# A change to a kernel

A Trainium2 kernel in Tile. Each change is traced through the code before it is run; then its result is given, and at the end why.

## The inputs

From the reference program:

~~~python
D_MODEL = 2048
BATCH = 1
SEQ = 256
DEPTH = 1
GRID_W = 64
CTX_LEN = 256
D_CONV = 2048
CONV_WIDTH = 31
D_RNN = 2048
RNN_BLOCKS = 16
RNN_BW = D_RNN // RNN_BLOCKS
SHORT_CONV = 4
LRU_C = 8.0
EPS = 1e-6
SPLITS = [D_CONV, 2 * D_CONV, 3 * D_CONV, 3 * D_CONV + D_RNN, 3 * D_CONV + 2 * D_RNN,
          3 * D_CONV + 2 * D_RNN + D_MODEL]
D_IN = 3 * D_CONV + 2 * D_RNN + 2 * D_MODEL
RX0 = 3 * D_CONV
RX1 = RX0 + D_RNN
kernel_name = "hybrid_conformer_rglru_dit_block"
_drawn_inputs = setup_inputs
def setup_inputs(seed: int = 0) -> dict:
    key = jax.random.key(seed)
    ks = jax.random.split(key, 24)
    f32 = jnp.float32
    nrm = lambda k, shape, s: jax.random.normal(k, shape, f32) * s
    a0 = jax.random.uniform(ks[20], (DEPTH, 2, D_RNN), f32, 0.9, 0.999)
    s0 = a0 ** (1.0 / LRU_C)
    return {
        "x": nrm(ks[0], (BATCH, SEQ, D_MODEL), 1.0),
        "c": nrm(ks[1], (BATCH, D_MODEL), 1.0),
        "ctx": nrm(ks[2], (BATCH, CTX_LEN, D_MODEL), 1.0),
        "c_ctx": nrm(ks[3], (D_MODEL,), 1.0),
        "w_ada": nrm(ks[4], (DEPTH, D_MODEL, 3 * D_MODEL), 0.5 * D_MODEL ** -0.5),
        "b_ada": nrm(ks[5], (DEPTH, 3 * D_MODEL), 0.01),
        "norm_g": 1.0 + nrm(ks[6], (DEPTH, D_MODEL), 0.05),
        "w_in": nrm(ks[7], (DEPTH, D_MODEL, D_IN), D_MODEL ** -0.5),
        "b_in": nrm(ks[8], (DEPTH, D_IN), 0.01),
        "conv_dw": nrm(ks[9], (DEPTH, CONV_WIDTH, D_CONV), CONV_WIDTH ** -0.5),
        "conv_dw_b": nrm(ks[10], (DEPTH, D_CONV), 0.01),
        "conv_ln_g": 1.0 + nrm(ks[11], (DEPTH, D_CONV), 0.05),
        "conv_ln_b": nrm(ks[12], (DEPTH, D_CONV), 0.01),
        "w_conv_out": nrm(ks[13], (DEPTH, D_CONV, D_MODEL), D_CONV ** -0.5),
        "rnn_conv": nrm(ks[14], (DEPTH, 2, SHORT_CONV, D_RNN), SHORT_CONV ** -0.5),
        "rnn_conv_b": nrm(ks[15], (DEPTH, 2, D_RNN), 0.01),
        "rnn_w_r": nrm(ks[16], (DEPTH, 2, RNN_BLOCKS, RNN_BW, RNN_BW), RNN_BW ** -0.5),
        "rnn_b_r": nrm(ks[17], (DEPTH, 2, D_RNN), 0.01),
        "rnn_w_i": nrm(ks[18], (DEPTH, 2, RNN_BLOCKS, RNN_BW, RNN_BW), RNN_BW ** -0.5),
        "rnn_b_i": nrm(ks[19], (DEPTH, 2, D_RNN), 0.01),
        "rnn_lam": jnp.log(s0) - jnp.log1p(-s0),
        "w_rnn_out": nrm(ks[21], (DEPTH, D_RNN, D_MODEL), D_RNN ** -0.5),
        "w_o": nrm(ks[22], (DEPTH, D_MODEL, D_MODEL), D_MODEL ** -0.5),
        "final_g": 1.0 + nrm(ks[23], (D_MODEL,), 0.05),
    }
def setup_inputs(seed=0):
    import zlib
    import numpy as np
    out = dict(_drawn_inputs(seed))
    spreads = {}
    factors = {'b_ada': 4.516,
     'norm_g': 3.827,
     'b_in': 6.527,
     'conv_dw_b': 8.0,
     'conv_ln_g': 8.0,
     'conv_ln_b': 61.501,
     'rnn_conv_b': 7.09,
     'rnn_b_r': 64.0,
     'rnn_b_i': 51.813}
    for name, (base, spread) in spreads.items():
        noise = np.random.default_rng([zlib.crc32(name.encode()), seed]).standard_normal(out[name].shape)
        drawn = base * np.exp(spread * noise) if base else spread * noise
        out[name] = __import__('jax').numpy.asarray(drawn.astype(out[name].dtype))
    for name, factor in factors.items():
        out[name] = (out[name] * factor).astype(out[name].dtype)
    return out
~~~

## The kernel

This version passes the check below.

~~~python
from collections import deque
from contextlib import ExitStack
import concourse.bass as bass
import concourse.tile as tile
from concourse import mybir
from concourse._compat import with_exitstack
F32 = mybir.dt.float32
F32R = mybir.dt.float32r
AF = mybir.ActivationFunctionType
ALU = mybir.AluOpType
PSUM = bass.MemoryType.PSUM
ADD, MUL, SUB = ALU.add, ALU.mult, ALU.subtract
P = 128
KT = 16
T = 256
GW = 64
CW = 31
NEARLY = 7
XRB = 4
EPS = 1e-6
BUD_XR, BUD_ZR, BUD_R, BUD, BUD_LN = 8.5, 2.8, 3.0, 3.0, 2.6
HSB = 2
SG = 4
BA, BG, BZC, BXR, BZR, BGC, BGR = 0, 16, 32, 48, 64, 80, 96
_PCOLS = {}
_n = 0
for _name, _w in (("b_in", 112), ("b_ada", 96), ("norm_g", 32), ("dw", KT * CW), ("dwb", KT), ("lng", KT),
                  ("lnb", KT), ("rconv", 2 * 4 * KT), ("rcb", 2 * KT), ("br", 2 * KT), ("bi", 2 * KT),
                  ("lam", 2 * KT), ("ident", P), ("sel", 2), ("cc", 2 * KT)):
    _PCOLS[_name] = (_n, _w)
    _n += _w
NPAR = _n
OUT = (2, P, 2048)
XZ = []
for _m in range(KT):
    if NEARLY + _m < KT:
        XZ.append(BXR + NEARLY + _m)
    XZ.append(BZR + _m)
def block_order():
    seq = [("in", b) for b in XZ]
    for m in range(KT):
        seq += [("in", BA + m), ("in", BG + m)]
    seq += [("in", BZC + m) for m in range(KT)]
    seq += [("in", BGR + m) for m in range(KT)]
    seq += [("rnn", m) for m in range(KT)]
    seq += [("in", BGC + m) for m in range(KT)]
    seq += [("conv", m) for m in range(KT)]
    seq += [("o", m) for m in range(KT)]
    return seq
@with_exitstack
def block_kernel(ctx, tc, xcat, xtok, fgrow, par, wada, wearly, wall, wgate, out):
    nc = tc.nc
    V, A, PE, SP = nc.vector, nc.scalar, nc.tensor, nc.sync
    const = ctx.enter_context(tc.tile_pool(name="const", bufs=1))
    wraw_p = ctx.enter_context(tc.tile_pool(name="wraw", bufs=4))
    whl_p = ctx.enter_context(tc.tile_pool(name="whl", bufs=4))
    ps = ctx.enter_context(tc.tile_pool(name="ps", bufs=NEARLY, space=PSUM))
    def psum(name):
        return ps.tile([P, 512], F32, tag="b", name=name)
    pt = const.tile([P, NPAR], F32, name="pt")
    SP.dma_start(out=pt, in_=par)
    def pc(name, i, n=1):
        a, w = _PCOLS[name]
        return pt[:, a + i:a + i + n]
    def pall(name):
        a, w = _PCOLS[name]
        return pt[:, a:a + w]
    ones = const.tile([P, P], F32, name="ones")
    V.memset(ones, 1.0 / 2048.0)
    sel4 = const.tile([P, P], F32, name="sel4")
    V.memset(sel4, 0.0)
    for q in range(4):
        V.memset(sel4[32 * q:32 * q + 1, :], 1.0)
    epst = const.tile([P, 1], F32, name="epst")
    V.memset(epst, EPS)
    csil = const.tile([P, KT, 32], F32, name="csil")
    V.memset(csil, 0.0)
    A.activation(out=csil[:, :, 0:2], in_=pall("cc").rearrange("p (k v) -> p k v", v=2), func=AF.Silu)
    sh2 = const.tile([P, KT, 2], F32, name="sh2")
    sc2 = const.tile([P, KT, 2], F32, name="sc2")
    gth = const.tile([P, KT], F32, name="gth")
    hbin = const.tile([P, 112], F32, name="hbin")
    V.tensor_scalar(out=hbin, in0=pall("b_in"), scalar1=0.5, scalar2=None, op0=MUL)
    hdw = pall("dw")
    V.tensor_scalar(out=hdw, in0=hdw, scalar1=0.5, scalar2=None, op0=MUL)
    hbr = const.tile([P, 2 * KT], F32, name="hbr")
    V.tensor_scalar(out=hbr, in0=pall("br"), scalar1=0.5, scalar2=None, op0=MUL)
    hbi = const.tile([P, 2 * KT], F32, name="hbi")
    V.tensor_scalar(out=hbi, in0=pall("bi"), scalar1=0.5, scalar2=None, op0=MUL)
    m4sp = const.tile([P, 2 * KT], F32, name="m4sp")
    p2sp = const.tile([P, 2 * KT], F32, name="p2sp")
    sp_a = const.tile([P, 2 * KT], F32, name="sp_a")
    sp_b = const.tile([P, 2 * KT], F32, name="sp_b")
    sp_c = const.tile([P, 2 * KT], F32, name="sp_c")
    def softplus():
        lam = pall("lam")
        A.activation(out=sp_a, in_=lam, func=AF.Abs)
        A.activation(out=sp_a, in_=sp_a, func=AF.Exp, scale=-1.0)
        V.tensor_scalar(out=sp_b, in0=sp_a, scalar1=2.0, scalar2=None, op0=ADD)
        V.reciprocal(out=sp_b, in_=sp_b)
        V.tensor_tensor(out=sp_a, in0=sp_a, in1=sp_b, op=MUL)
        V.tensor_tensor(out=sp_b, in0=sp_a, in1=sp_a, op=MUL)
        V.tensor_scalar(out=sp_c, in0=sp_b, scalar1=1.0 / 17, scalar2=1.0 / 15, op0=MUL, op1=ADD)
        for d in (13, 11, 9, 7, 5, 3, 1):
            V.tensor_tensor(out=sp_c, in0=sp_c, in1=sp_b, op=MUL)
            V.tensor_scalar(out=sp_c, in0=sp_c, scalar1=1.0 / d, scalar2=None, op0=ADD)
        V.tensor_tensor(out=sp_c, in0=sp_c, in1=sp_a, op=MUL)
        V.tensor_scalar(out=sp_a, in0=lam, scalar1=-1.0, scalar2=0.0, op0=MUL, op1=ALU.max)
        V.scalar_tensor_tensor(out=sp_c, in0=sp_c, scalar=2.0, in1=sp_a, op0=MUL, op1=ADD)
        V.tensor_scalar(out=m4sp, in0=sp_c, scalar1=-4.0, scalar2=None, op0=MUL)
        V.tensor_scalar(out=p2sp, in0=sp_c, scalar1=2.0, scalar2=None, op0=MUL)
    xh = const.tile([P, KT, 2, T], F32R, name="xh")
    xl = const.tile([P, KT, 2, T], F32R, name="xl")
    hbuf = const.tile([P, KT, T], F32, name="hbuf")
    def split(hi, lo, src):
        A.activation(out=hi, in_=src, func=AF.Copy)
        V.tensor_tensor(out=lo, in0=src, in1=hi.bitcast(F32), op=SUB)
    def load(src, n=1024):
        raw = wraw_p.tile([P, 1024], F32, tag="raw", name="raw")
        SP.dma_start(out=raw[:, :n], in_=src)
        return raw
    def wsplit_hi(raw):
        hi = whl_p.tile([P, 1024], F32R, tag="whi", name="whi")
        A.activation(out=hi, in_=raw, func=AF.Copy)
        return hi
    def wsplit_lo(raw, hi):
        lo = whl_p.tile([P, 1024], F32R, tag="wlo", name="wlo")
        V.tensor_tensor(out=lo, in0=raw, in1=hi.bitcast(F32), op=SUB)
        return lo
    def wsplit(raw, n=1024):
        hi = whl_p.tile([P, 1024], F32R, tag="whi", name="whi")
        lo = whl_p.tile([P, 1024], F32R, tag="wlo", name="wlo")
        split(hi[:, :n], lo[:, :n], raw[:, :n])
        return hi, lo
    def rsqrt(dst, tmp, src):
        A.activation(out=dst, in_=src, func=AF.Sqrt, bias=epst)
        V.reciprocal(out=dst, in_=dst)
        V.tensor_tensor(out=tmp, in0=dst, in1=dst, op=MUL)
        V.scalar_tensor_tensor(out=tmp, in0=src, scalar=EPS, in1=tmp, op0=ADD, op1=MUL)
        V.tensor_scalar(out=tmp, in0=tmp, scalar1=-0.5, scalar2=1.5, op0=MUL, op1=ADD)
        V.tensor_tensor(out=dst, in0=dst, in1=tmp, op=MUL)
    def ada_mms(acc, raw, rnd):
        for q in range(4):
            PE.matmul(out=acc[32 * q:32 * q + 32, :], lhsT=csil[:, 4 * rnd + q, :], rhs=raw[:, T * q:T * q + T],
                      start=(rnd == 0), stop=(rnd == 3), tile_position=(0, 32 * q))
    def ada_row(acc, row_p):
        row = row_p.tile([P, T], F32, tag="row", name="row", bufs=2)
        A.activation(out=row, in_=acc, func=AF.Copy)
        return row
    def ada_sum(tp, row):
        for i in range(2):
            PE.matmul(out=tp[:, i, :], lhsT=row[:, P * i:P * i + P], rhs=pall("sel"), start=True, stop=True)
    def ada_fin(row, g):
        tp = ps0.tile([P, 2, 2], F32, tag="ada", name="tp")
        ada_sum(tp, row)
        j, grp = g % 8, g // 8
        dst = (sh2, sc2)[grp][:, 2 * j:2 * j + 2, :]
        V.tensor_tensor(out=dst, in0=tp, in1=pc("b_ada", 4 * g, 4).rearrange("p (k v) -> p k v", v=2), op=ADD)
        if grp == 1:
            V.scalar_tensor_tensor(out=dst, in0=dst, scalar=1.0,
                                   in1=pc("norm_g", 4 * j, 4).rearrange("p (k v) -> p k v", v=2),
                                   op0=ADD, op1=MUL)
    def stat_mm(acc, x, i):
        q = i % 4
        PE.matmul(out=acc[32 * q:32 * q + 32, :], lhsT=ones[:, :32], rhs=x, start=(i < 4), stop=(i >= KT - 4),
                  tile_position=(0, 32 * q))
    def stat_sum(dst, tmp, acc):
        V.tensor_copy(tmp, acc)
        tot = psum("tot")[:, :T]
        PE.matmul(out=tot, lhsT=sel4, rhs=tmp, start=True, stop=True)
        V.tensor_copy(dst, tot)
    def mm3(acc, first, last, triples):
        n = len(triples)
        for i, (w, x) in enumerate(triples):
            PE.matmul(out=acc, lhsT=w, rhs=x, start=(first and i == 0), stop=(last and i == n - 1))
    with ExitStack() as st:
        ps0 = st.enter_context(tc.tile_pool(name="ps0", bufs=1, space=PSUM))
        sp = st.enter_context(tc.tile_pool(name="start", bufs=1))
        ada_p = st.enter_context(tc.tile_pool(name="ada", bufs=8))
        row_p = st.enter_context(tc.tile_pool(name="row", bufs=2))
        xlo = hbuf.rearrange("p (k s) t -> p k (s t)", s=2)
        xhi = sp.tile([P, KT // 2, 512], F32, name="xhi")
        for i in range(4):
            SP.dma_start(out=(xlo, xhi)[i // 2][:, 4 * (i % 2):4 * (i % 2) + 4, :], in_=xcat[:, 4 * i:4 * i + 4, :])
        def xin(k):
            return (xlo, xhi)[k // 8][:, k % 8, :]
        sqs = sp.tile([P, 512], F32, name="sqs")
        rinv = sp.tile([P, 512], F32, name="rinv")
        rtmp = sp.tile([P, 512], F32, name="rtmp")
        rms = sp.tile([P, 512], F32, name="rms")
        softplus()
        ms = psum("ms")
        for k in range(KT):
            sq = row_p.tile([P, 512], F32, tag="sq", name="sq", bufs=3)
            A.activation(out=sq, in_=xin(k), func=AF.Square)
            stat_mm(ms, sq, k)
        def rms_scale():
            V.tensor_copy(sqs, ms)
            tot = ps0.tile([P, 512], F32, tag="ada", name="tot")
            PE.matmul(out=tot, lhsT=sel4, rhs=sqs, start=True, stop=True)
            V.tensor_copy(rms, tot)
            rsqrt(rinv, rtmp, rms)
        def scale(k):
            V.tensor_tensor(out=xin(k), in0=xin(k), in1=rinv, op=MUL)
        def early(j, w2):
            ks = (2 * j, 2 * j + 1)
            for s in range(2):
                for k in ks:
                    xk = xin(k)[:, T * s:T * s + T]
                    V.tensor_scalar(out=xk, in0=xk, scalar1=sc2[:, k, 1 - s:2 - s], scalar2=sh2[:, k, 1 - s:2 - s],
                                    op0=MUL, op1=ADD)
            for k in ks:
                split(xh[:, k].rearrange("p s t -> p (s t)"), xl[:, k].rearrange("p s t -> p (s t)"), xin(k))
            def products(m):
                hi, lo = w2[m // 4]
                tr3 = []
                for i, k in enumerate(ks):
                    c = 256 * (m % 4) + 128 * i
                    tr3 += [(hi[:, c:c + 128], xh[:, k]), (hi[:, c:c + 128], xl[:, k]), (lo[:, c:c + 128], xh[:, k])]
                mm3(acc0[m].rearrange("p (s t) -> p s t", s=2), j == 0, j == 7, tr3)
            return [lambda m=m: products(m) for m in range(NEARLY)]
        rms_scale()
        acc0 = [psum(f"xr{m}") for m in range(NEARLY)]
        todo = []
        cuts = ((0, 1024), (1024, 256 * NEARLY))
        for j in range(8):
            for i, g in enumerate((8 + j, j)):
                acc = ps0.tile([P, T], F32, tag="ada", name="ada")
                for rnd in range(4):
                    raw = ada_p.tile([P, 1024], F32, tag="ada", name="adaraw")
                    SP.dma_start(out=raw, in_=wada[g, rnd])
                    ada_mms(acc, raw, rnd)
                row = ada_row(acc, row_p)
                if i == 0:
                    wt = [load(wearly[j, :, a:b], b - a) for a, b in cuts]
                    w2 = [wsplit(w, b - a) for w, (a, b) in zip(wt, cuts)]
                for f in todo[:2]:
                    f()
                ada_fin(row, g)
                if i == 0:
                    for f in todo[2:3]:
                        f()
                    scale(2 * j)
                    scale(2 * j + 1)
                todo = todo[3 - i:]
            for f in todo:
                f()
            todo = early(j, w2)
    seq = block_order()
    NS = len(seq)
    raws, parts = {}, {}
    def stage_load(s):
        if s < NS:
            raws[s] = [load(wall[s, h]) for h in range(2)]
    late = []
    def stage_split(s, h):
        for k, raw, hi in late:
            parts[k] = (hi, wsplit_lo(raw, hi))
        late.clear()
        if s < NS:
            raw = raws[s][h]
            late.append(((s, h), raw, wsplit_hi(raw)))
    def block_mms(s, acc, movh, movl, half):
        hi, lo = parts.pop((s, half))
        tr3 = []
        for kk in range(8):
            k = 8 * half + kk
            w = hi[:, 128 * kk:128 * kk + 128]
            tr3 += [(w, movh(k)), (w, movl(k))]
        for kk in range(8):
            tr3 += [(lo[:, 128 * kk:128 * kk + 128], movh(8 * half + kk))]
        mm3(acc, half == 0, half == 1, tr3)
    both = (lambda k: xh[:, k], lambda k: xl[:, k])
    lat = (lambda k: xh[:, k, 1, :], lambda k: xl[:, k, 1, :])
    ctxp = (lambda k: xh[:, k, 0, :], lambda k: xl[:, k, 0, :])
    side = deque()
    carry = [0.0]
    queue = deque([[] for _ in range(8)])
    def defer(n, f):
        queue[n].append(f)
    def run_deferred():
        for f in queue.popleft():
            f()
        queue.append([])
    def run_side(budget):
        carry[0] += budget
        while side and carry[0] > 0:
            cost, f = side.popleft()
            f()
            carry[0] -= cost
        if not side:
            carry[0] = min(carry[0], 0.0)
    ph1 = ExitStack()
    rp = ph1.enter_context(tc.tile_pool(name="rnn", bufs=2))
    XR, HU = {}, {}
    emitted = [-1]
    have_h, have_z, done, held, xr_done = set(), set(), set(), [], []
    def seg(t, d):
        v = t.rearrange("p (s t) -> p s t", s=2)
        return v if d == 0 else v[:, ::-1, :]
    def tap(d, j, m):
        return pc("rconv", (d * 4 + j) * KT + m)
    def r_evac(m, acc):
        xr = XR[m] = rp.tile([P, 2, T], F32, tag="xr", name="xr", bufs=XRB)
        A.activation(out=xr, in_=acc.rearrange("p (s t) -> p s t", s=2), func=AF.Identity,
                     bias=pc("b_in", BXR + m))
        for h in (2 * m, 2 * m + 1):
            r_tick(h)
        if m == KT - 1:
            for h in range(2 * KT, 2 * KT + 3 + SG):
                r_tick(h)
    def r_first(h):
        m, d = h // 2, h % 2
        xc = rp.tile([P, 512], F32, tag="xc", name="xc", bufs=5)
        HU[h] = {"xc": xc}
        A.activation(out=seg(xc, d), in_=XR[m], func=AF.Identity, scale=tap(d, 0 if d else 3, m),
                     bias=pc("rcb", d * KT + m))
        gw = HU[h]["gw"] = rp.tile([P, 256], F32, tag="gw", name="gw", bufs=2)
        SP.dma_start(out=gw, in_=wgate[m, :, 256 * d:256 * d + 256])
    def r_tap(h, j):
        m, d = h // 2, h % 2
        xr, xc = XR[m], seg(HU[h]["xc"], d)
        if d == 0:
            o, i, w = xc[:, :, j:], xr[:, :, :T - j], tap(0, 3 - j, m)
        else:
            o, i, w = xc[:, :, :T - j], xr[:, :, j:], tap(1, j, m)
        V.scalar_tensor_tensor(out=o, in0=i, scalar=w, in1=o, op0=MUL, op1=ADD)
    def r_split_hi(h):
        u = HU[h]
        u["gh"] = rp.tile([P, 256], F32R, tag="gh", name="gh", bufs=2)
        A.activation(out=u["gh"], in_=u["gw"], func=AF.Copy)
        u["ch"] = rp.tile([P, 512], F32R, tag="ch", name="ch", bufs=2)
        A.activation(out=u["ch"], in_=u["xc"], func=AF.Copy)
    def r_split_lo(h, i):
        u = HU[h]
        if i == 0:
            u["gl"] = rp.tile([P, 256], F32R, tag="gl", name="gl", bufs=2)
            V.tensor_tensor(out=u["gl"], in0=u["gw"], in1=u["gh"].bitcast(F32), op=SUB)
        else:
            u["cl"] = rp.tile([P, 512], F32R, tag="cl", name="cl", bufs=2)
            V.tensor_tensor(out=u["cl"], in0=u["xc"], in1=u["ch"].bitcast(F32), op=SUB)
    def r_gates(h):
        m, d = h // 2, h % 2
        u = HU[h]
        gh, gl, ch, cl = u["gh"], u["gl"], u["ch"], u["cl"]
        u["tr"] = rp.tile([P, 512], F32, tag="tr", name="tr", bufs=SG + 2)
        u["ti"] = rp.tile([P, 512], F32, tag="ti", name="ti", bufs=SG + 1)
        u["a"] = rp.tile([P, 512], F32, tag="a", name="a", bufs=SG + 1)
        i = h % 2 * KT + m
        for q, dst, hb in ((0, u["tr"], hbr), (1, u["ti"], hbi)):
            acc = psum("gate")
            c = 128 * q
            mm3(acc, True, True, [(gh[:, c:c + 128], ch), (gh[:, c:c + 128], cl), (gl[:, c:c + 128], ch)])
            A.activation(out=dst, in_=acc, func=AF.Tanh, scale=0.5, bias=hb[:, i:i + 1])
        A.activation(out=u["a"], in_=u["tr"], func=AF.Exp, scale=m4sp[:, i:i + 1], bias=m4sp[:, i:i + 1])
        A.activation(out=u["tr"], in_=u["tr"], func=AF.Tanh, scale=p2sp[:, i:i + 1], bias=p2sp[:, i:i + 1])
        if h % SG == SG - 1:
            for g in range(h - SG + 1, h + 1):
                A.activation(out=HU[g]["tr"], in_=HU[g]["tr"], func=AF.Sqrt)
    def r_mul(h, i):
        u = HU[h]
        if i == 0:
            V.scalar_tensor_tensor(out=u["tr"], in0=u["a"], scalar=1.0, in1=u["tr"], op0=ADD, op1=MUL)
        elif i == 1:
            V.scalar_tensor_tensor(out=u["ti"], in0=u["ti"], scalar=1.0, in1=u["xc"], op0=ADD, op1=MUL)
        else:
            V.tensor_tensor(out=u["ti"], in0=u["ti"], in1=u["tr"], op=MUL)
    def r_scan(h):
        u = HU[h]
        r = (lambda t: t) if h % 2 == 0 else (lambda t: t[:, ::-1])
        V.tensor_tensor_scan(out=r(u["tr"]), data0=r(u["a"]), data1=r(u["ti"]), initial=0.0, op0=MUL, op1=ADD)
    def r_sum(h):
        m = h // 2
        f, b = HU.pop(h - 1)["tr"], HU.pop(h)["tr"]
        del XR[m]
        have_h.add(m)
        if m not in have_z:
            V.tensor_tensor(out=hbuf[:, m], in0=f[:, T:], in1=b[:, :T], op=ADD)
        else:
            hs = rp.tile([P, T], F32, tag="hs", name="hs", bufs=HSB)
            V.tensor_tensor(out=hs, in0=f[:, T:], in1=b[:, :T], op=ADD)
            hz_product(m, hs)
    def hz_product(m, other):
        hb = hbuf[:, m]
        V.scalar_tensor_tensor(out=hb, in0=other, scalar=0.25, in1=hb, op0=MUL, op1=MUL)
        if xr_done:
            hz_split(m)
        else:
            held.append(m)
    def hz_split(m):
        done.add(m)
        defer_split(xh[:, m, 0, :], xl[:, m, 0, :], hbuf[:, m])
    def defer_split(hi, lo, src):
        defer(0, lambda: A.activation(out=hi, in_=src, func=AF.Copy))
        defer(1, lambda: V.tensor_tensor(out=lo, in0=src, in1=hi.bitcast(F32), op=SUB))
    def r_tick(t):
        s1, s2, s3, s4, s5 = (x if 0 <= x < 2 * KT else None for x in (t - 1, t - 2, t - 3, t - 4, t - 3 - SG))
        def add(x, cost, f, *args):
            if x is not None:
                side.append((cost, lambda: f(x, *args)))
        if t < 2 * KT:
            side.append((0.0, lambda: r_first(t)))
        add(s2, 0.0, r_split_hi)
        add(s1, 0.66, r_tap, 1)
        add(s4, 0.6, r_mul, 1)
        add(s1, 0.66, r_tap, 2)
        add(s5, 0.6, r_mul, 0)
        add(s1, 0.66, r_tap, 3)
        add(s2, 0.34, r_split_lo, 0)
        add(s5, 0.6, r_mul, 2)
        add(s2, 0.6, r_split_lo, 1)
        add(s5, 0.6, r_scan)
        if s5 is not None and s5 % 2:
            add(s5, 1.1, r_sum)
        add(s3, 0.0, r_gates)
        side.append((0.0, lambda: emitted.__setitem__(0, t)))
    def evac_zr(m, acc):
        tz = rp.tile([P, T], F32, tag="tz", name="tz", bufs=2)
        direct = m not in have_h
        zz = hbuf[:, m] if direct else rp.tile([P, T], F32, tag="hs", name="zz", bufs=HSB)
        A.activation(out=tz, in_=acc, func=AF.Tanh, scale=0.5, bias=hbin[:, BZR + m:BZR + m + 1])
        A.activation(out=zz, in_=acc, func=AF.Identity, bias=pc("b_in", BZR + m))
        if direct:
            have_z.add(m)
        def product():
            V.scalar_tensor_tensor(out=zz, in0=tz, scalar=1.0, in1=zz, op0=ADD, op1=MUL)
            if not direct:
                have_z.add(m)
                hz_product(m, zz)
        defer(0, product)
    gt = {"n": None, "raw": deque(), "loaded": 0}
    def gt_load():
        n = gt["loaded"]
        if n < 32:
            raw = tp2.tile([P, 1024], F32, tag="gtraw", name="gtraw")
            SP.dma_start(out=raw, in_=wada[16 + n // 4, n % 4])
            gt["raw"].append(raw)
            gt["loaded"] = n + 1
    def gt_step():
        if gt["n"] is None or gt["n"] >= 40:
            return
        j, r = divmod(gt["n"], 5)
        gt["n"] += 1
        if j < 0:
            if r > 2:
                gt_load()
            return
        if r == 0:
            gt["acc"] = psum("ada")[:, :T]
        if r < 4:
            ada_mms(gt["acc"], gt["raw"].popleft(), r)
            gt_load()
            if r == 3:
                gt["row"] = ada_row(gt["acc"], tp2)
        else:
            tp = psum("tp")[:, :4].rearrange("p (a b) -> p a b", b=2)
            ada_sum(tp, gt["row"])
            for i in range(2):
                A.activation(out=gth[:, 2 * j + i:2 * j + i + 1], in_=tp[:, i, 0:1], func=AF.Identity,
                             bias=pc("b_ada", 4 * (16 + j) + 2 * i))
            if j == 7:
                V.tensor_scalar(out=gth, in0=gth, scalar1=0.5, scalar2=None, op0=MUL)
    def slot(s, mov, N, budget):
        acc = psum(f"acc{s}")
        view = acc[:, :N] if N == T else acc.rearrange("p (s t) -> p s t", s=2)
        stage_load(s + 3)
        for h in range(2):
            block_mms(s, view, *mov, h)
            stage_split(s + 2, h)
            run_deferred()
            run_side(budget / 2)
        gt_step()
        return acc if N == 512 else acc[:, :N]
    s = 0
    stage_load(0)
    stage_load(1)
    for h in range(2):
        stage_split(0, h)
    pend = deque()
    def evac_pending(most):
        while pend and (emitted[0] >= 2 * (pend[0][0] - XRB) + 2 or len(pend) > most):
            while emitted[0] < 2 * (pend[0][0] - XRB) + 2:
                run_side(0.5)
            r_evac(*pend.popleft())
    for m in range(NEARLY):
        todo[m]()
        if m == 3:
            stage_split(1, 0)
        pend.append((m, acc0[m]))
        evac_pending(NEARLY)
    stage_split(1, 1)
    stage_load(2)
    for b in XZ:
        if b >= BZR:
            evac_zr(b - BZR, slot(s, lat, T, BUD_ZR))
        else:
            pend.append((b - BXR, slot(s, both, 512, BUD_XR)))
            if b == BXR + KT - 1:
                xr_done.append(True)
        evac_pending(3)
        if xr_done and held:
            hz_split(held.pop(0))
        s += 1
    evac_pending(0)
    while held:
        hz_split(held.pop(0))
    vb = hbuf
    tgc = vb
    av = {}
    ready = []
    ph2 = ExitStack()
    ph2_open = []
    def open_ph2():
        nonlocal cv, zc, tp2, p2
        ph1.close()
        cp = ph2.enter_context(tc.tile_pool(name="conv", bufs=1))
        tp2 = ph2.enter_context(tc.tile_pool(name="ctmp", bufs=2))
        cv = cp.tile([P, KT, T], F32, name="cv")
        zc = cp.tile([P, KT, T], F32, name="zc")
        p2 = cp.tile([P, KT, T], F32, name="p2")
        gt["n"] = -2
    cv = zc = tp2 = p2 = mps = None
    def conv_ops(ms):
        ops = []
        def first(m):
            A.activation(out=cv[:, m], in_=vb[:, m], func=AF.Identity,
                         scale=hdw[:, m * CW + 15:m * CW + 16], bias=pc("dwb", m))
        def tapop(m, j):
            d = j - 15
            n = GW - abs(d)
            o0, i0 = max(0, -d), max(0, d)
            o = cv[:, m].rearrange("p (r c) -> p r c", c=GW)[:, :, o0:o0 + n]
            i = vb[:, m].rearrange("p (r c) -> p r c", c=GW)[:, :, i0:i0 + n]
            V.scalar_tensor_tensor(out=o, in0=i, scalar=hdw[:, m * CW + j:m * CW + j + 1], in1=o, op0=MUL, op1=ADD)
        def mean(m):
            nonlocal mps
            if m == 0:
                mps = psum("mps")[:, :T]
            stat_mm(mps, cv[:, m], m)
        for m in ms:
            ops.append((0.0, lambda m=m: first(m)))
        for j in range(CW):
            if j != 15:
                for m in ms:
                    ops.append((0.37, lambda m=m, j=j: tapop(m, j)))
            if j == 10 and ms[0]:
                for m in ms:
                    ops.append((0.0, lambda m=m: mean(m - 2)))
        if ms[-1] == KT - 1:
            for m in ms:
                ops.append((0.0, lambda m=m: mean(m)))
        return ops
    def vtmp(name):
        if tp2 is None:
            return rp.tile([P, T], F32, tag="tz", name=name, bufs=2)
        return tp2.tile([P, T], F32, tag="ag", name=name, bufs=3)
    def evac_a(m, acc):
        av[m] = vtmp("av")
        A.activation(out=av[m], in_=acc, func=AF.Identity, bias=pc("b_in", BA + m))
    def evac_g(m, acc):
        assert m in done
        tg = vtmp("tg")
        A.activation(out=tg, in_=acc, func=AF.Tanh, scale=0.5, bias=hbin[:, BG + m:BG + m + 1])
        V.scalar_tensor_tensor(out=vb[:, m], in0=tg, scalar=1.0, in1=av.pop(m), op0=ADD, op1=MUL)
        ready.append(m)
    def feed():
        if tp2 is None and not side and not av and not any(queue):
            open_ph2()
        while tp2 is not None and len(ready) > 1:
            side.extend(conv_ops((ready.pop(0), ready.pop(0))))
    feed()
    for m in range(KT):
        evac_a(m, slot(s, lat, T, BUD if tp2 else BUD_R))
        s += 1
        evac_g(m, slot(s, lat, T, BUD if tp2 else BUD_R))
        feed()
        s += 1
    if tp2 is None:
        run_side(1e9)
        while any(queue):
            run_deferred()
        feed()
    for m in range(KT):
        acc = slot(s, lat, T, BUD)
        A.activation(out=zc[:, m], in_=acc, func=AF.Silu, bias=pc("b_in", BZC + m))
        s += 1
    rstd = tp2.tile([P, T], F32, tag="rstd", name="rstd", bufs=1)
    mean = tp2.tile([P, T], F32, tag="mean", name="mean", bufs=1)
    var = tp2.tile([P, T], F32, tag="var", name="var", bufs=1)
    vps = None
    lsq = {}
    def ln_center(m):
        V.tensor_tensor(out=cv[:, m], in0=cv[:, m], in1=mean, op=SUB)
        sq = tp2.tile([P, T], F32, tag="sq", name="sq", bufs=4)
        A.activation(out=sq, in_=cv[:, m], func=AF.Square)
        lsq[m] = sq
        ln_var(m - 3)
    def ln_var(m):
        if m >= 0:
            nonlocal vps
            if m == 0:
                vps = psum("vps")[:, :T]
            stat_mm(vps, lsq.pop(m), m)
    def ln_rstd():
        ln_var(KT - 3)
        ln_var(KT - 2)
        ln_var(KT - 1)
        stat_sum(var, rstd, vps)
        rsqrt(rstd, mean, var)
    def ln_a(m):
        V.tensor_tensor(out=cv[:, m], in0=cv[:, m], in1=rstd, op=MUL)
        A.activation(out=cv[:, m], in_=cv[:, m], func=AF.Silu, scale=pc("lng", m), bias=pc("lnb", m))
    def ln_b(m):
        V.tensor_tensor(out=cv[:, m], in0=cv[:, m], in1=zc[:, m], op=MUL)
        split(xh[:, m, 0, :], xl[:, m, 0, :], cv[:, m])
    side.append((1.0, lambda: stat_sum(mean, rstd, mps)))
    for m in range(KT):
        side.append((0.4, lambda m=m: ln_center(m)))
    side.append((5.0, ln_rstd))
    for m in range(KT + 1):
        if m < KT:
            side.append((0.4, lambda m=m: ln_a(m)))
        if m:
            side.append((0.8, lambda m=m: ln_b(m - 1)))
    for m in range(KT):
        acc = slot(s, lat, T, BUD)
        A.activation(out=p2[:, m], in_=acc, func=AF.Tanh, scale=0.5, bias=hbin[:, BGR + m:BGR + m + 1])
        s += 1
    for m in range(KT):
        acc = slot(s, ctxp, T, BUD)
        V.scalar_tensor_tensor(out=p2[:, m], in0=p2[:, m], scalar=1.0, in1=acc, op0=ADD, op1=MUL)
        s += 1
    for m in range(KT):
        acc = slot(s, lat, T, BUD_LN)
        A.activation(out=tgc[:, m], in_=acc, func=AF.Tanh, scale=0.5, bias=hbin[:, BGC + m:BGC + m + 1])
        s += 1
    run_side(1e9)
    xo = cv.rearrange("p k t -> p (k t)")
    gtb = zc[:, :8].rearrange("p k t -> p (k t)")
    fgb = zc[:, 8:].rearrange("p k t -> p (k t)")
    SP.dma_start(out=fgb, in_=bass.AP(fgrow.tensor, 0, [[0, P], [1, 2048]]))
    for i in range(2):
        SP.dma_start(out=xo[:, 2048 * i:2048 * i + 2048], in_=xtok[i])
    for m in range(KT):
        dg = tp2.tile([P, P], F32, tag="dg", name="dg")
        V.tensor_scalar(out=dg, in0=pall("ident"), scalar1=gth[:, m:m + 1], scalar2=2048.0, op0=MUL, op1=MUL)
        acc = slot(s, ctxp, T, 0.0)
        gps = psum("gps")[:, :P]
        PE.matmul(out=gps, lhsT=ones, rhs=dg, start=True, stop=True)
        A.activation(out=gtb[:, P * m:P * m + P], in_=gps, func=AF.Copy)
        V.scalar_tensor_tensor(out=tgc[:, m], in0=tgc[:, m], scalar=1.0, in1=acc, op0=ADD, op1=MUL)
        V.tensor_tensor(out=p2[:, m], in0=p2[:, m], in1=tgc[:, m], op=ADD)
        split(xh[:, m, 1, :], xl[:, m, 1, :], p2[:, m])
        s += 1
    ssq = tp2.tile([P, 2, 4], F32, tag="ssq", name="ssq", bufs=1)
    rt = tp2.tile([P, 2], F32, tag="rt", name="rt", bufs=1)
    rn = tp2.tile([P, 2], F32, tag="rn", name="rn", bufs=1)
    ms2 = tp2.tile([P, 2, 2], F32, tag="ms2", name="ms2", bufs=1)
    A.activation(out=rn[:, 0:1], in_=epst, func=AF.Sqrt)
    def ochunk(c, i):
        return xo[:, 2048 * i + 512 * c:2048 * i + 512 * c + 512]
    def evac_o(c, i, acc):
        o = ochunk(c, i)
        j = 2 * (2 * c + i)
        t = vb[:, j:j + 2].rearrange("p a t -> p (a t)")
        V.tensor_tensor(out=t, in0=acc, in1=gtb[:, 512 * c:512 * c + 512], op=MUL)
        V.tensor_tensor(out=o, in0=o, in1=t, op=ADD)
        A.activation(out=t, in_=o, func=AF.Square, accum_out=ssq[:, i, c:c + 1])
        if c < 3:
            V.tensor_tensor(out=o, in0=o, in1=fgb[:, 512 * c:512 * c + 512], op=MUL)
    def o_mms(acc, s, kq, h, i):
        hi, lo = parts[s, h]
        for w, y in ((hi, xh), (hi, xl), (lo, xh)):
            for kk in range(2):
                k = 4 * kq + 2 * h + kk
                PE.matmul(out=acc, lhsT=y[:, k, 1, P * i:P * i + P], rhs=w[:, 512 * kk:512 * kk + 512],
                          start=(k == 0 and w is hi and y is xh), stop=(k == KT - 1 and w is lo))
    def finish(i):
        r, v = rn[:, i:i + 1], ms2[:, i, 0:1]
        V.tensor_tensor(out=ms2[:, i], in0=ssq[:, i, 0:2], in1=ssq[:, i, 2:4], op=ADD)
        V.tensor_tensor(out=v, in0=v, in1=ms2[:, i, 1:2], op=ADD)
        V.tensor_scalar(out=v, in0=v, scalar1=1.0 / 2048.0, scalar2=None, op0=MUL)
        rsqrt(r, rt[:, i:i + 1], v)
        o = ochunk(3, i)
        V.scalar_tensor_tensor(out=o, in0=o, scalar=r, in1=fgb[:, 1536:2048], op0=MUL, op1=MUL)
        SP.dma_start(out=out[i, :, 1536:2048], in_=o)
        for c in range(3):
            o = ochunk(c, i)
            if c == 1:
                V.tensor_scalar(out=o, in0=o, scalar1=r, scalar2=None, op0=MUL)
            else:
                A.activation(out=o, in_=o, func=AF.Copy, scale=r)
            SP.dma_start(out=out[i, :, 512 * c:512 * c + 512], in_=o)
    for c in range(4):
        accs = [psum(f"o{c}{i}") for i in range(2)]
        for kq in range(2 if c == 3 else 4):
            stage_load(s + 3)
            for h in range(2):
                for i in range(2):
                    o_mms(accs[i], s, kq, h, i)
                del parts[s, h]
                stage_split(s + 2, h)
            s += 1
        if c < 3:
            for i in range(2):
                evac_o(c, i, accs[i])
    stage_split(NS, 0)
    for i in range(2):
        for q in range(2):
            for h in range(2):
                o_mms(accs[i], s + q, 2 + q, h, i)
        evac_o(3, i, accs[i])
        finish(i)
    ph2.close()
def _pack(i):
    import numpy as np
    def cols(a):
        a = np.asarray(a)
        return np.moveaxis(a.reshape(a.shape[:-1] + (-1, P)), -1, 0)
    sel = np.zeros((P, 2), np.float32)
    for q in range(4):
        for v in range(2):
            sel[32 * q + v, v] = 1.0
    two = lambda a: np.repeat(cols(a)[:, :, None], 2, axis=2)
    cc = np.stack([cols(i["c"][0]), cols(i["c_ctx"])], axis=2)
    parts = {
        "b_in": cols(i["b_in"][0]), "b_ada": two(i["b_ada"][0]), "norm_g": two(i["norm_g"][0]),
        "dw": np.moveaxis(cols(i["conv_dw"][0]), 1, 2), "dwb": cols(i["conv_dw_b"][0]),
        "lng": cols(i["conv_ln_g"][0]), "lnb": cols(i["conv_ln_b"][0]),
        "rconv": cols(i["rnn_conv"][0]), "rcb": cols(i["rnn_conv_b"][0]), "br": cols(i["rnn_b_r"][0]),
        "bi": cols(i["rnn_b_i"][0]), "lam": cols(i["rnn_lam"][0]), "ident": np.eye(P, dtype=np.float32),
        "sel": sel, "cc": cc,
    }
    par = np.concatenate([parts[n].reshape(P, -1) for n in _PCOLS], axis=1)
    xcat = np.concatenate([cols(i["ctx"][0]).transpose(0, 2, 1), cols(i["x"][0]).transpose(0, 2, 1)], axis=2)
    wada = i["w_ada"][0].reshape(4, 4, P, 24, 256).transpose(3, 0, 2, 1, 4).reshape(24, 4, P, 1024)
    def tiles(w):
        return w.reshape(KT, P, -1, P).transpose(2, 1, 0, 3)
    mats = {"in": tiles(i["w_in"][0]), "conv": tiles(i["w_conv_out"][0]), "rnn": tiles(i["w_rnn_out"][0])}
    wo = i["w_o"][0].reshape(4, 2, 2, P, 4, 512).transpose(4, 0, 1, 3, 2, 5).reshape(KT, 2, P, 1024)
    wall = np.stack([wo[m] if a == "o" else mats[a][m].reshape(P, 2, 1024).transpose(1, 0, 2)
                     for a, m in block_order()])
    e = mats["in"][BXR:BXR + NEARLY].reshape(NEARLY, P, 8, 2 * P)
    wearly = e.transpose(2, 1, 0, 3).reshape(8, P, NEARLY * 256)
    g = np.stack([i["rnn_w_r"][0], i["rnn_w_i"][0]], axis=1)
    wgate = g.transpose(2, 3, 0, 1, 4).reshape(KT, P, 512)
    return {"xcat": xcat, "xtok": i["x"][0].reshape(OUT), "fgrow": i["final_g"].reshape(1, -1), "par": par, "wada": wada, "wearly": wearly, "wall": wall, "wgate": wgate}
def unpack(o):
    return o.reshape(1, T, KT * P)
def kernel(**inputs):
    import numpy as _np
    import concourse.bacc as _bacc
    import concourse.tile as _tile
    from concourse import mybir as _mybir
    from concourse.bass_utils import run_bass_kernel_spmd as _run
    nc = _bacc.Bacc("TRN2", target_bir_lowering=False, num_devices=1)
    arrays, args = {}, []
    for name, a in _pack({k: _np.asarray(v) for k, v in inputs.items()}).items():
        a = _np.ascontiguousarray(a)
        arrays[f"in_{name}_dram"] = a
        args.append(nc.dram_tensor(f"in_{name}_dram", a.shape, _mybir.dt.from_np(a.dtype), kind="ExternalInput").ap())
    args.append(nc.dram_tensor("out_0_dram", OUT, _mybir.dt.float32, kind="ExternalOutput").ap())
    with _tile.TileContext(nc) as tc:
        with tc.manual_schedule():
            block_kernel(tc, *args)
    r = _run(nc, [arrays], core_ids=[0])
    return unpack(r.results[0]["out_0_dram"])
~~~

## The check

Each version is built for the chip and then run in the instruction-level simulator with its race detector on. The run must end, and the outputs must be finite and agree with the reference within bounds. A version can fail by a data race, a semaphore race, a deadlock, NaN or inf, wrong values, a read of memory that it has not written, or a refusal by the build. The simulator fills memory that was never written with NaN and refuses most reads of bytes that still belong to an earlier tile. Tile gives a tile its slot at its first write; tiles of one tag take their slots in the order in which the code first writes them, while other ready work may be reordered; a deadlock over slots is found when the kernel is built.

## Change 1, to the kernel above

~~~diff
--- before.py
+++ after.py
@@ -345,15 +345,18 @@
         gh, gl, ch, cl = u["gh"], u["gl"], u["ch"], u["cl"]
         u["tr"] = rp.tile([P, 512], F32, tag="tr", name="tr", bufs=SG + 2)
         u["ti"] = rp.tile([P, 512], F32, tag="ti", name="ti", bufs=SG + 1)
-        u["a"] = rp.tile([P, 512], F32, tag="a", name="a", bufs=SG + 1)
         i = h % 2 * KT + m
         for q, dst, hb in ((0, u["tr"], hbr), (1, u["ti"], hbi)):
             acc = psum("gate")
             c = 128 * q
             mm3(acc, True, True, [(gh[:, c:c + 128], ch), (gh[:, c:c + 128], cl), (gl[:, c:c + 128], ch)])
             A.activation(out=dst, in_=acc, func=AF.Tanh, scale=0.5, bias=hb[:, i:i + 1])
+    def r_exp(h):
+        u, i = HU[h], h % 2 * KT + h // 2
+        u["a"] = rp.tile([P, 512], F32, tag="a", name="a", bufs=SG + 1)
         A.activation(out=u["a"], in_=u["tr"], func=AF.Exp, scale=m4sp[:, i:i + 1], bias=m4sp[:, i:i + 1])
         A.activation(out=u["tr"], in_=u["tr"], func=AF.Tanh, scale=p2sp[:, i:i + 1], bias=p2sp[:, i:i + 1])
+    def r_sqrt(h):
         if h % SG == SG - 1:
             for g in range(h - SG + 1, h + 1):
                 A.activation(out=HU[g]["tr"], in_=HU[g]["tr"], func=AF.Sqrt)
@@ -400,19 +403,21 @@
                 side.append((cost, lambda: f(x, *args)))
         if t < 2 * KT:
             side.append((0.0, lambda: r_first(t)))
-        add(s2, 0.0, r_split_hi)
         add(s1, 0.66, r_tap, 1)
         add(s4, 0.6, r_mul, 1)
+        add(s3, 0.0, r_gates)
         add(s1, 0.66, r_tap, 2)
         add(s5, 0.6, r_mul, 0)
+        add(s3, 0.0, r_exp)
         add(s1, 0.66, r_tap, 3)
+        add(s5, 0.6, r_mul, 2)
+        add(s2, 0.0, r_split_hi)
+        add(s5, 0.6, r_scan)
         add(s2, 0.34, r_split_lo, 0)
-        add(s5, 0.6, r_mul, 2)
         add(s2, 0.6, r_split_lo, 1)
-        add(s5, 0.6, r_scan)
         if s5 is not None and s5 % 2:
             add(s5, 1.1, r_sum)
-        add(s3, 0.0, r_gates)
+        add(s3, 0.0, r_sqrt)
         side.append((0.0, lambda: emitted.__setitem__(0, t)))
     def evac_zr(m, acc):
         tz = rp.tile([P, T], F32, tag="tz", name="tz", bufs=2)
~~~

### Trace

1. Hunks in order.
 - `r_gates` loses the Exp and second Tanh. New `r_exp` holds them with tile `a` (tag "a", 5 slots), and new `r_sqrt` holds the grouped Sqrt over `tr`.
 - `r_tick` moves `r_gates` and `r_exp` forward into the tick. It moves `r_split_hi` (tags gh, ch) from second place to after the second `r_mul`, puts `r_scan` before the two `r_split_lo`, and puts `r_sqrt` last. No shape or slot count changes.

2. Names and values: does each read have a writer? In tick t, gates take h=t-3, whose gh, ch, gl and cl come from tick t-1. `r_exp` reads `tr` after the gate Tanh. For h=3, `r_sqrt` runs at the end of tick 6, after `r_exp(3)`. `r_mul(0,0)` is in tick 7, so it sees Sqrt output and a written `a`. Operands and bias columns are unchanged; the index is again `h % 2 * KT + h // 2`. Values close.

3. Slots of a, ti, tr, xc.
 - a[h] is written in tick h+3 and last read by the scan in tick h+7; a[h+5] comes in tick h+8. ti is the same.
 - tr[h] for even h is last read by `r_sum` in tick h+8; tr[h+6] comes in tick h+9.
 - xc[h] is last read by `r_mul(h,1)` in tick h+4; xc[h+5] comes in tick h+5.
 - gh[h] and ch[h] are read by gates in tick h+3; the next user of the slot comes in tick h+4.
 All keep reader before writer.

4. Slots of gw: 2. `r_first(t)` issues `SP.dma_start(out=gw, ...)` at the head of tick t into the slot of gw[t-2]. The readers of gw[t-2] are `r_split_hi` (ScalarE) and `r_split_lo(·,0)` (VectorE), both later in tick t. So that DMA waits on later code, and weight loads queue behind it on SP. Formerly `r_split_hi` followed at zero cost in the same `run_side` call. Now six costed operations precede it: 3·0.66 + 3·0.6 = 3.78.

5. Can ScalarE reach a weight split that needs a load behind that DMA before it reaches `r_split_hi`? Slot s issues `stage_load(s + 3)`; slot s+1 issues `stage_split(s + 2, h)` in its own numbering, which consumes that load. So if `r_first` lands at the end of slot s-1 and `r_split_hi` is not issued within slot s, the wsplit in slot s+1 comes first on ScalarE.

6. Budgets by hand. Tick costs: t0 0, t1 1.98, t2 and t3 2.92, t4 to t6 3.52, t7 5.32; later odd ticks 5.32, even ones 6.42. The sum through t24 is 18.38 + 5.32 + 9·6.42 + 8·5.32 = 124.04. The XZ slots give 9·8.5 + 16·2.8 = 121.3. Pending blocks 13 and 14 need emitted 20 and 22 and are popped; block 15 needs 24, so `evac_pending(0)` calls `run_side(0.5)` six times, to 124.3. Tick 24's marker runs with about 0.26 left; `r_first(25)` and one tap follow in that call. gw[25] now waits for gw[23].

7. Slot 25 (first BA slot, `BUD_R` 3.0) issues `stage_load(28)` on SP behind gw[25]. It spends 0.26 + 3.0 = 3.26 < 3.78, so `r_split_hi(23)` is not issued. Slot 26 then issues `stage_split(28, 0)`: ScalarE `wsplit_hi` on raw[28][0].
 Cycle: gw[25] on SP waits for `r_split_hi(23)` on ScalarE; that stands behind the wsplit of raw[28]; that waits for a load behind gw[25] on SP. The Trainium skill's DMA page has semaphore waits happening on the issuing sequencer before dispatch, and its PSUM page has ScalarE queues strict FIFO, so neither side passes its head.

8. Would the old order have met this? Its `r_split_hi` was issued in the same call. Its other gw reader, on VectorE, had 3.18 ahead, and the matching `wsplit_lo` comes half a slot later, after another 1.5. So the old order stayed clear.

9. PSUM: gates still take two "b" tiles, each evacuated by Tanh. At slot 0, four pending accumulators, the slot's own and two gates make 7 of 7. No fault there.

10. Weighing. Values and races close. The gw cycle follows from issue order at tick 25 / slot 26, if `tc.manual_schedule()` keeps the written order on each engine. Its code is not shown; a scheduler that lets ready loads pass the blocked gw DMA would escape. The likelier forecast is a deadlock over the gw slot, found at build.

Verdict before the run: it deadlocks (chance of passing: 30 in 100).

### Result

The version deadlocked.

~~~text
DeadlockException: Deadlock detected!
Tile gw_1817 (needed by I-1818, InstDMACopy from kernel.py::319) is waiting for a slot of tag 'gw' (without tag= or offset=, a tile's tag is its name) of pool 'rnn' (bufs=2); all of that tag's slots are held by gw_1616, gw_1752.
If the tiles on a line above must be live at the same time, raise bufs= for their tag or give some of them another tag.
  line 768, in kernel: with _tile.TileContext(nc) as tc:
~~~

## Trying a fix

Steps 4 and 7 found it: gw_1817 is the tile that the DMA I-1818 needs, likely gw[25]; gw_1616 and gw_1752, holding both slots, are likely gw[23] and gw[24]. The load must follow `r_split_lo(s2, 0)`, the old tile's last reader; two slots then suffice.

~~~diff
--- before.py
+++ after.py
@@ -316,4 +316,6 @@
         A.activation(out=seg(xc, d), in_=XR[m], func=AF.Identity, scale=tap(d, 0 if d else 3, m),
                      bias=pc("rcb", d * KT + m))
+    def r_load(h):
+        m, d = h // 2, h % 2
         gw = HU[h]["gw"] = rp.tile([P, 256], F32, tag="gw", name="gw", bufs=2)
         SP.dma_start(out=gw, in_=wgate[m, :, 256 * d:256 * d + 256])
@@ -415,4 +417,5 @@
         add(s5, 0.6, r_scan)
         add(s2, 0.34, r_split_lo, 0)
+        add(t if t < 2 * KT else None, 0.0, r_load)
         add(s2, 0.6, r_split_lo, 1)
         if s5 is not None and s5 % 2:
~~~

The load of gw[t] now follows both readers of gw[t-2] in the code, so its wait points only backward, whatever the budget. gw[t] is still written in tick t, ahead of its first read in tick t+2. No tile or byte is added, and the costs stay. The remaining risk is a second slot wait that the first hid; the counts of the other tags show none. Chance of passing: 90 in 100.

The patched version passed the check.

The run confirms the later load for the check; nothing ran on a chip. The patch removes the wait on later code itself and gives up part of the load's lead inside a tick. "likely gw[25]" is false: the message's id gaps, 136 and 65, fit gw[7], gw[8] and gw[9]. "The load must follow" is too strong: the kernel above passed with the load first and `r_split_hi` right behind it.

## Why change 1 failed

The cycle closes long before tick 25. Tick 9 starts at cost 30.12, and its `r_first(9)` falls in slot 4, where the running budget reaches 31.1. `r_split_hi(7)`, behind 3.78 of costed work, needs a budget above 33.90. After slot 5 the budget is 3·8.5 + 3·2.8 = 33.90, a tie; the loop demands `carry[0] > 0`, and the deadlock implies that rounding did not help. Slot 5 queues raw[8]'s loads on SP behind gw[9]'s DMA, and slot 6 puts `wsplit_hi` of raw[8] ahead of `r_split_hi(7)` on ScalarE.

Before the change `r_split_hi` followed `r_first` at zero cost in the same call. `r_split_lo(7, 0)`, with 3.18 ahead, was reached at 33.30, still within slot 5. The rule comes from the code: where a refill waits on a reader that comes later in the code, no work that needs a load queued behind the refill may stand ahead of that reader on the reader's engine.

On a chip. The build stops while the instructions are being ordered, so no program exists and nothing reaches a chip.

The trace in hindsight. Steps 4, 5 and 7 reached the true cycle, but not the first place where it is met: step 7 worked tick 25 and slot 26, whose sums hold on recount (124.04, 121.3, 3.26 < 3.78), and no earlier tick was tried against step 5's condition. The first try's cause took its gw numbers from there.

Step 1 is false in "after the second `r_mul`": `r_split_hi` now follows the third, `add(s5, 0.6, r_mul, 2)`; step 4 counts three. The result settles step 10's doubt: no ready load was let past the blocked gw DMA. The patched version passes with two slots, which bears out the wait on later code as the fault.

To carry over. When the reader that frees a rotating slot is moved later within a budgeted work list, run the budget from the first ticks on, ties included, and check whether work that needs a load queued behind the refill DMA can come ahead of that reader on the reader's engine.
